# A change to a kernel

A Trainium2 kernel in Tile for eight cores. Each change is traced through the code before it is run; then its result is given, and at the end why.

## The inputs

From the reference program:

~~~python
D_MODEL = 1024
BATCH = 1
SEQ = 256
DEPTH = 2
DEC_BATCH = 1
DEC_SEQ = 256
PAST_LEN = 128
HY_WIDTH = D_MODEL // 2
HY_ORDER = 2
FILT_EMB = 33
FILT_BANDS = (FILT_EMB - 1) // 2
FILT_HIDDEN = 64
DECAY_TARGET = 1e-2
FAST_DECAY_PCT = 0.3
SLOW_DECAY_PCT = 1.5
N_DIR = 2
HEAD_DIM = 64
N_Q_HEADS = (D_MODEL // 2) // HEAD_DIM
N_KV_HEADS = 2
GQA_GROUP = N_Q_HEADS // N_KV_HEADS
WINDOW = 128
BLOCK = 128
ROPE_THETA = 10000.0
ATTN_WIDTH = N_Q_HEADS * HEAD_DIM
KV_WIDTH = N_KV_HEADS * HEAD_DIM
HY_COLS = (HY_ORDER + 1) * HY_WIDTH
IN_COLS = HY_COLS + ATTN_WIDTH + 2 * KV_WIDTH + 2 * D_MODEL
SPLITS = (HY_COLS, HY_COLS + ATTN_WIDTH, HY_COLS + ATTN_WIDTH + KV_WIDTH,
          HY_COLS + ATTN_WIDTH + 2 * KV_WIDTH, HY_COLS + ATTN_WIDTH + 2 * KV_WIDTH + D_MODEL)
PEER_HEADS = 8
N_KEYS = 128
N_EXPERTS = N_KEYS * N_KEYS
PEER_TOPK = 16
PEER_QDIM = 256
PEER_HALF = PEER_QDIM // 2
PEER_CHUNK = 128
EPS = 1e-6
kernel_name = "hybrid_hyena_swa_peer_encoder"
~~~

The reference program's inputs, by name, type and shape, before any split over the cores:

~~~text
x_prompt: bfloat16 [1, 256, 1024]
x_sample: bfloat16 [1, 256, 1024]
c_prompt: bfloat16 [1, 1024]
c_sample: bfloat16 [1, 1024]
w_mod: bfloat16 [2, 1024, 6144]
b_mod: bfloat16 [2, 6144]
g_norm1: bfloat16 [2, 1024]
g_norm2: bfloat16 [2, 1024]
w_in: bfloat16 [2, 1024, 4352]
conv_w: bfloat16 [2, 3, 1536]
conv_b: bfloat16 [2, 1536]
f_w1: bfloat16 [2, 33, 64]
f_b1: bfloat16 [2, 64]
f_freq: bfloat16 [2, 64]
f_w2: bfloat16 [2, 64, 64]
f_b2: bfloat16 [2, 64]
f_w3: bfloat16 [2, 64, 2048]
f_bias: bfloat16 [2, 2, 512]
q_gain: bfloat16 [2, 64]
k_gain: bfloat16 [2, 64]
sink: bfloat16 [2, 8]
w_pa: bfloat16 [2, 512, 1024]
w_pb: bfloat16 [2, 512, 1024]
w_out: bfloat16 [2, 1024, 1024]
peer_wq: bfloat16 [2, 1024, 2048]
peer_k1: bfloat16 [2, 128, 128]
peer_k2: bfloat16 [2, 128, 128]
peer_u: bfloat16 [2, 16384, 1024]
peer_v: bfloat16 [2, 16384, 1024]
~~~

## The kernel

This version passes the check below. Parts that the changes do not touch are left out, as marked.

~~~python
import math
import numpy as np
import concourse.bass as bass
from concourse import mybir
from concourse.kernels.custom_comms.mesh import tile_mesh_allgather_device, tile_mesh_alltoall_device
F32, F16, BF16, F32R = mybir.dt.float32, mybir.dt.float16, mybir.dt.bfloat16, mybir.dt.float32r
U32, I32 = mybir.dt.uint32, mybir.dt.int32
ALU = mybir.AluOpType
ACT = mybir.ActivationFunctionType
AX = mybir.AxisListType
RG = [list(range(8))]
CORES = ("core_a", "core_b", "hbm")
NEG = -1.0e30
YS = 64.0
def input_shard_spec():
    return {
        "w_mod": (None, None, CORES),
        "b_mod": (None, CORES),
        "peer_u": (None, CORES, None),
        "peer_v": (None, CORES, None),
    }
def _round11(a):
    b = a.astype(np.float32).view(np.uint32)
    return ((b + np.uint32(0x800)) & np.uint32(0xFFFFF000)).view(np.float32)
# ... lines 25 to 52 left out
def kernel(tc, ins, outs):
    nc = tc.nc
    V, S, G, PE, SY = nc.vector, nc.scalar, nc.gpsimd, nc.tensor, nc.sync
# ... lines 56 to 63 left out
    with tc.sbuf_pool(name="cst", bufs=1) as cst, tc.sbuf_pool(name="wts", bufs=1) as wts, \
# ... lines 65 to 67 left out
        def bank(pool, name, dt=F32):
            return pool.tile([128, 512 if dt == F32 else 1024], dt, name=name, tag=pool.name)
        def gate(dst, src):
            G.tensor_copy(dst, src.to_broadcast(list(dst.shape)))
        rowsC = cst.tile([16, 128], BF16, name="rowsC")
        SY.dma_start(out=rowsC[0:8, :], in_=ins["c_prompt"][0, :].rearrange("(k p) -> k p", p=128))
        S.dma_start(out=rowsC[8:16, :], in_=ins["c_sample"][0, :].rearrange("(k p) -> k p", p=128))
        idf = cst.tile([128, 128], F32, name="idf")
        SY.dma_start(out=idf[:], in_=d_id[:, :])
        xt = act.tile([128, 4, 1024], BF16, name="xt", tag="s3")
        SY.dma_start(out=xt[:, 0:2, :], in_=ins["x_prompt"][0].rearrange("(i p) d -> p i d", p=128))
        S.dma_start(out=xt[:, 2:4, :], in_=ins["x_sample"][0].rearrange("(i p) d -> p i d", p=128))
        rowsA = cst.tile([44, 128], BF16, name="rowsA")
        G.dma_start(out=rowsA[0:12, :], in_=ins["b_mod"][:, :].rearrange("l (i p) -> (l i) p", p=128))
        G.dma_start(out=rowsA[12:28, :], in_=ins["g_norm1"][:, :].rearrange("l (k p) -> (l k) p", p=128))
        G.dma_start(out=rowsA[28:44, :], in_=ins["g_norm2"][:, :].rearrange("l (k p) -> (l k) p", p=128))
        wm = [None, None]
        def load_wm(l, after=None):
            wm[l] = wts.tile([128, 8, 768], BF16, name=f"wm{l}", tag="w16", bufs=3)
            if after is not None:
                gate(wm[l][0:1, 0:8:4, 0], after)
            for k in range(2):
                (S if l == 0 and k else SY).dma_start(out=wm[l][:, 4 * k:4 * k + 4, :], in_=ins["w_mod"][l, 512 * k:512 * k + 512, :].rearrange("(kt p) n -> p kt n", p=128))
        load_wm(0)
        rowsB = cst.tile([30, 64], BF16, name="rowsB")
# ... lines 93 to 100 left out
        def load_win(l, parts, n, after=None, eng=None):
            if win[l] is None:
                win[l] = wts.tile([128, 8, 640], BF16, name=f"win{l}", tag="w16", bufs=3)
            w = win[l]
            nk = 8 // n
            for hk in parts:
                ks = slice(nk * hk, nk * hk + nk)
                if after is not None:
                    (eng or G).tensor_copy(w[0:1, nk * hk, 0:640:64], after.to_broadcast([1, 10]))
                src = ins["w_in"][l].rearrange("(kt p) n -> p kt n", p=128)[:, ks]
                cols = [(0, 64, pid * 64), (192, 64, pid * 64 + 1536), (256, 64, sown * 64 + 2048), (320, 64, sown * 64 + 2176), (64, 64, pid * 64 + 512), (128, 64, pid * 64 + 1024),
                        (384, 128, pid * 128 + 2304), (512, 128, pid * 128 + 3328)]
                for o, n, c in cols:
                    SY.dma_start(out=w[:, ks, o:o + n], in_=src[:, :, bass.ds(c, n)])
        modall = cst.tile([128, 2, 48, 2], F32, name="modall")
        load_win(0, (0,), 2)
        idb = cst.tile([128, 128], BF16, name="idb")
        idh = cst.tile([128, 128], F16, name="idh")
        V.tensor_copy(idb[:], idf[:])
        V.tensor_copy(idh[:], idf[:])
        ones = cst.tile([128, 128], F32, name="ones")
        V.memset(ones[:], 1.0)
        eps = cst.tile([128, 1], F32, name="eps")
        V.memset(eps[:], 1e-6)
        mhalf = cst.tile([128, 8], F32, name="mhalf")
        V.memset(mhalf[:], -0.5)
        pC = psC.tile([128, 16], BF16, name="pC", tag="psC")
        PE.transpose(pC[:], rowsC[:], idb[0:16, 0:16])
        sig = cst.tile([128, 16], F32, name="sig")
        S.activation(sig[:], pC[:], ACT.Sigmoid)
        S.activation(tmp.tile([1, 1], F32, name="dum", bufs=1)[:], sig[0:1, 0:1], ACT.Sqrt, bias=eps[0:1], scale=0.0)
        sil = cst.tile([128, 2, 8], F32, name="sil")
        V.tensor_mul(sil[:].rearrange("p s k -> p (s k)"), sig[:], pC[:])
        silT = cst.tile([128, 8, 4], F16, name="silT")
        V.tensor_copy(silT[:, :, 0:2], sil[:].rearrange("p s k -> p k s"))
        V.tensor_sub(silT[:, :, 2:4], sil[:].rearrange("p s k -> p k s"), silT[:, :, 0:2])
        ss = cst.tile([128, 4], F32, name="ss")
        junk = tmp.tile([128, 1024], BF16, name="junk", tag="t2k")
        junk2 = tmp.tile([128, 1024], BF16, name="junk2", tag="t2k")
# ... lines 140 to 145 left out
        modown = cst.tile([128, 2, 6, 8], F32, name="modown")
        A1 = cst.tile([128, 2, 8, 2], F32, name="A1")
        A1o = cst.tile([128, 2, 8], F32, name="A1o")
        A2o = cst.tile([128, 2, 8], F32, name="A2o")
        prmB = cst.tile([128, 30], F32, name="prmB")
        def mod_stage(l):
            pm = psB.tile([128, 6, 4], F32, name="pm", tag="psB")
# ... lines 153 to 157 left out
            ms = tmp.tile([128, 6, 2], F32, name="ms", bufs=1)
# ... lines 159 to 163 left out
        def mod_gather(l, ms):
            tile_mesh_allgather_device(tc, modall[:, l, :, :].rearrange("p (r i) s -> p r (i s)", r=8), ms[:].rearrange("p i s -> p (i s)"), "R p f -> S p R f", replica_groups=RG)
        def mod_finish(l):
            g1 = prm[:, 12 + 8 * l:20 + 8 * l]
            g2 = prm[:, 28 + 8 * l:36 + 8 * l]
            for s in range(2):
                V.scalar_tensor_tensor(A1[:, l, :, s], mod5[:, l, 1, :, s], 1.0, g1, ALU.add, ALU.mult)
            V.tensor_copy(modown[:, l], mod5[:, l, :, :, bass.ds(sown, 1)].rearrange("p j k s -> p j (k s)"))
            V.scalar_tensor_tensor(A1o[:, l], modown[:, l, 1], 1.0, g1, ALU.add, ALU.mult)
            V.scalar_tensor_tensor(A2o[:, l], modown[:, l, 4], 1.0, g2, ALU.add, ALU.mult)
        rr = cst.tile([128, 4], F32, name="rr")
        S.activation(rr[:], ss[:], ACT.Sqrt, bias=eps[:], scale=1.0 / 1024)
        V.reciprocal(rr[:], rr[:])
        pA = psC.tile([128, 44], BF16, name="pA", tag="psC")
        V.tensor_copy(pA[0:1, 0:2], junk2[0:1, 0:2])
        PE.transpose(pA[:], rowsA[:], idb[0:44, 0:44])
        prm = cst.tile([128, 44], F32, name="prm")
        V.tensor_copy(prm[:], pA[:])
        mod_gather(0, mod_stage(0))
        dhi = act.tile([128, 4, 128], F16, name="dhi", tag="mg")
        dlo = act.tile([128, 4, 128], F16, name="dlo", tag="mlo")
# ... lines 185 to 187 left out
        xh2 = [act.tile([128, 4, 512], F32, name="xh", tag=t) for t in ("s2", "s4")]
# ... lines 189 to 196 left out
        load_win(0, (1,), 2, modall[0:1, 0, 0, 0:1])
        mod_finish(0)
        hhi = act.tile([128, 8, 512], F16, name="hhi", tag="hall")
        hlo = act.tile([128, 8, 512], F16, name="hlo", tag="s1")
        for k in range(8):
            h32 = xh2[k // 4][:, k % 4]
            for s in range(2):
                sv = lambda t: t.rearrange("p (h s x) -> p s h x", h=2, s=2)[:, s]
                V.tensor_scalar(sv(h32), sv(h32), A1[:, 0, k, s:s + 1], mod5[:, 0, 0, k, s:s + 1], ALU.mult, ALU.add)
            S.copy(hhi[:, k], h32)
            (V if k % 3 == 2 else G).tensor_sub(hlo[:, k], h32, hhi[:, k])
        big = cst.tile([128, 2816], F32, name="big")
        gate(big[0:1, 0:1], modall[0:1, 0, 0, 0:1])
# ... lines 210 to 214 left out
        zT = cst.tile([33, 256], F32, name="zT")
        SY.dma_start(out=zT[:], in_=d_z[:, :])
        dec = cst.tile([128, 2, 2, 64], F32, name="dec")
        for k in range(2):
            SY.dma_start(out=dec[:, k], in_=d_dec[128 * k:128 * k + 128, :, bass.ds(pid * 64, 64)])
        pB = psC.tile([64, 30], BF16, name="pB", tag="psC")
# ... lines 221 to 226 left out
        F = wts.tile([128, 2048], F32, name="F", tag="ut", bufs=4)
        fb = tmp.tile([1, 2, 2, 64], BF16, name="fb", bufs=1)
        def filter_net():
            w12 = tmp.tile([128, 192], BF16, name="w12", bufs=1)
# ... lines 231 to 234 left out
            w3 = tmp.tile([128, 4, 64], BF16, name="w3", bufs=1)
            SY.dma_start(out=w3[:], in_=ins["f_w3"][:, :, :].rearrange("l k (g n) -> (l k) g n", g=4)[:, :, bass.ds(pid * 64, 64)])
            SY.dma_start(out=fb[:], in_=ins["f_bias"][:, :, bass.ds(pid * 64, 64)].unsqueeze(0))
            w12f = tmp.tile([128, 192], F32, name="w12f", bufs=1)
# ... lines 239 to 241 left out
            fc = tmp.tile([128, 3], F32, name="fc", bufs=1)
# ... lines 243 to 245 left out
            for st in range(2):
                ps = [psB.tile([128, 256], F32, name="pf", tag="psB") for _ in range(1 + st)]
                for l in range(2):
                    o = ps[l * st][64 * l:64 * l + 64]
                    if st == 0:
                        PE.matmul(o, lhsT=w12f[0:33, 64 * l:64 * l + 64], rhs=zT[:], start=True, stop=True)
                    else:
                        q = slice(64 * l, 64 * l + 64)
                        PE.matmul(o, lhsT=w12f[q, 128:192], rhs=F[q, 256:512], start=True, stop=True)
                for l in range(1 + st):
                    q = slice(64 * l, 64 * l + 64) if st else slice(0, 128)
# ... lines 257 to 262 left out
        def filters(l):
            q = slice(64 * l, 64 * l + 64)
            if l == 0:
                SY.dma_start(out=big[:], in_=d_big[:, :])
            hf = psB.tile([128, 2, 4, 64], F32, name="hf", tag="psB")
            for t in range(2):
                PE.matmul(hf[:, t].rearrange("p g n -> p (g n)"), lhsT=F[q, 512 + 128 * t:640 + 128 * t].bitcast(F32R), rhs=F[q, 0:256].bitcast(F32R), start=True, stop=True)
            hs = F[:, 1280:1792].rearrange("p (t g n) -> p t g n", t=2, g=4)
            for o in range(2):
                V.tensor_mul(hs[:, :, 2 * o:2 * o + 2, :], hf[:, :, 2 * o:2 * o + 2, :], dec[:])
            Pt = F[:, 768:1024].bitcast(F32R).rearrange("p (t o n) -> p t o n", t=2, o=2)
            Mt = F[:, 1024:1280].bitcast(F32R).rearrange("p (t o n) -> p t o n", t=2, o=2)
            hv = hs.rearrange("p t (o d) n -> p t o d n", o=2)
            V.tensor_add(hv[0:1, 0, :, 0], hv[0:1, 0, :, 0], fb[:, l])
            (V if l else G).tensor_add(Pt, hv[:, :, :, 0], hv[:, :, :, 1])
            (V if l else G).tensor_sub(Mt, hv[:, :, :, 0], hv[:, :, :, 1])
        def filters_fd(l, hold=None):
            Pt = F[:, 768:1024].bitcast(F32R).rearrange("p (t o n) -> p t o n", t=2, o=2)
            Mt = F[:, 1024:1280].bitcast(F32R).rearrange("p (t o n) -> p t o n", t=2, o=2)
            Hre[l] = cst.tile([128, 2, 4, 64], F32, name="Hre")
            Him[l] = cst.tile([128, 2, 4, 64], F32, name="Him")
            pH = psB.tile([128, 4, 2, 64], F32, name="pH", tag="psB")
            if hold is not None:
                V.tensor_copy(pH[0:1, 0, 0, 0:1], hold)
            for m in range(4):
                src = Pt if m < 2 else Mt
# ... lines 289 to 293 left out
        self32 = tmp.tile([128, 4, 64], F32, name="self32", tag="t2k")
# ... lines 295 to 300 left out
        sink = [cst.tile([128, 1], F32, name=f"sink{l}") for l in range(2)]
        kT = [cst.tile([128, 2, 128], BF16, name=f"kT{l}") for l in range(2)]
        def small(l):
            gb = tmp.tile([128, 2, 64], BF16, name="gb", bufs=1)
            if l == 0:
                gate(gb[0:1, :, 0], hhi[0:1, 2, 0:1])
            for k, nm in enumerate(("q_gain", "k_gain")):
                SY.dma_start(out=gb[:, k, :], in_=ins[nm][l:l + 1, :].to_broadcast([128, 64]))
            sb = tmp.tile([128, 1], BF16, name="sb", bufs=1)
            SY.dma_start(out=sb[:], in_=ins["sink"][l:l + 1, bass.ds(pid, 1)].to_broadcast([128, 1]))
            kk = tmp.tile([128, 2, 128], BF16, name="kk", bufs=1)
            if l == 0:
                gate(kk[0:1, :, 0], hhi[0:1, 2, 0:1])
            for k, nm in enumerate(("peer_k1", "peer_k2")):
                SY.dma_start(out=kk[:, k, :], in_=ins[nm][l])
            gq = tmp.tile([128, 2, 64], F32, name="gq", bufs=1)
            V.tensor_scalar(gq[:, 0], gb[:, 0], 0.125, None, ALU.mult)
            V.tensor_copy(gq[:, 1], gb[:, 1])
            rope[l] = cst.tile([128, 2, 2, 2, 64], F32, name="rope", tag="rope")
            for c, tb in enumerate((rcos, rsin)):
                for a in range(2):
                    (V if l else G).tensor_mul(rope[l][:, c, :, a], tb, gq[:, a].unsqueeze(1).to_broadcast([128, 2, 64]))
            V.tensor_copy(sink[l][:], sb[:])
            p = psC.tile([128, 2, 128], BF16, name="pk", tag="psC")
            for k in range(2):
                PE.transpose(p[:, k], kk[:, k], idb[:])
            V.tensor_copy(kT[l][:], p[:])
        small(0)
        iotx = cst.tile([128, 128, 16], F16, name="iotx")
        gate(iotx[0:1, 0, 0:1], hhi[0:1, 7, 0:1])
        G.iota(iotx[:], pattern=[[1, 128], [0, 16]], base=0, channel_multiplier=0, allow_small_or_imprecise_dtypes=True)
        xT = [act.tile([128, 8, 64], F32, name=f"xT{i}") for i in range(2)]
        sel = cst.tile([128, 4, 64], BF16, name="sel")
        V.tensor_copy(sel[:], self32[:])
        p = psC.tile([128, 512], F32, name="pxT", tag="psC")
# ... lines 336 to 338 left out
        V.tensor_copy(xT[0][:].rearrange("p k t -> p (k t)"), p[:])
        uT = [None] * 4
        vt = [None] * 4
        def load_un(l, c, after=None, dst=None):
            uns = []
            for q in range(2):
                un = tmp.tile([128, 2, 1024], BF16, name="un", tag="un", bufs=2) if dst is None else dst[:, 2 * q:2 * q + 2]
                if after is not None:
                    gate(un[0:1, 0, 0:1], after)
                SY.dma_start(out=un[:] if dst is None else un, in_=ins["peer_u"][l, 512 * c + 256 * q:512 * c + 256 * q + 256, :].rearrange("(j p) d -> p j d", p=128))
                uns.append(un)
            return uns
        def load_u(l, c, after=None, hold=None, onact=False, uns=None, hold2=None):
            uns = uns or load_un(l, c, after)
            t = wts.tile([128, 8, 512], BF16, name="uT", tag="ut", bufs=4)
            for q in range(2):
                for k in range(0, 8, 4):
                    p = psC.tile([128, 4, 256], BF16, name="pu", tag="psC")
                    if hold is not None:
                        V.tensor_copy(p[0:1, 0, 0:2], hold)
                        hold = None
                    if q and hold2 is not None:
                        V.tensor_copy(p[0:1, 0, 0:2], hold2)
                    for i in range(4):
                        for j in range(2):
                            PE.transpose(p[:, i, 128 * j:128 * j + 128], uns[q][:, j, 128 * (k + i):128 * (k + i) + 128], idb[:])
                    (S.copy if k or q or onact else V.tensor_copy)(t[:, k:k + 4, 256 * q:256 * q + 256], p[:])
            uT[c] = t
        def load_v(l, c, after=None):
            t = wts.tile([128, 16, 256], BF16, name="vt", tag="ut", bufs=4)
            if after is not None:
                G.tensor_copy(t[0:1, 0, 0:1], after)
            SY.dma_start(out=t[:], in_=ins["peer_v"][l, :, 256 * c:256 * c + 256].rearrange("(j p) d -> p j d", p=128))
            vt[c] = t
        W = {}
        def load_wab(l, after=None):
            wab = wts.tile([128, 8, 1024], BF16, name="wab", tag="w16", bufs=3)
            if after is not None:
                gate(wab[0:1, 0, 0:1], after)
                gate(wab[64:65, 0, 0:1], after)
            SY.dma_start(out=wab[0:64], in_=ins["w_pa"][l].rearrange("(r p) d -> p r d", p=64))
            SY.dma_start(out=wab[64:128], in_=ins["w_pb"][l].rearrange("(r p) d -> p r d", p=64))
            W.setdefault(l, [None, None, [None, None]])[0] = wab
        def load_wo(l, after=None):
            wo = wts.tile([128, 8, 1024], BF16, name="wo", tag="w16", bufs=3)
            W[l][1] = wo
            if after is None:
                wo_part(l, 0, 8)
        def wo_part(l, k0, k1, after=None):
            wo = W[l][1]
            if after is not None:
                gate(wo[0:1, k0, 0:1], after)
            SY.dma_start(out=wo[:, k0:k1, :], in_=ins["w_out"][l].rearrange("(k p) d -> p k d", p=128)[:, k0:k1, :])
        def load_wq(l, h, after=None):
            t = wts.tile([128, 8, 1024], BF16, name="wq", tag="w16", bufs=3)
            if after is not None:
                gate(t[0:1, 0, 0:1024:512], after)
            for hh in range(2):
                c0 = 1024 * hh + 512 * h
                SY.dma_start(out=t[:, :, 512 * hh:512 * hh + 512], in_=ins["peer_wq"][l, :, c0:c0 + 512].rearrange("(k p) d -> p k d", p=128))
            W[l][2][h] = t
        def sumsq(pn, x, k0, kn, t0, tn, first, last, vec=False):
            sq = tmp.tile([128, kn, tn], F32, name="sq", tag="t2k")
            xs = x[:, k0:k0 + kn, t0:t0 + tn]
            if vec:
                V.tensor_mul(sq[:], xs, xs)
            else:
                S.activation(sq[:], xs, ACT.Square)
            sr = tmp.tile([128, tn], F32, name="sqr", bufs=3)
            V.tensor_reduce(sr[:], sq[:].rearrange("p k t -> p t k"), axis=AX.X, op=ALU.add)
            PE.matmul(pn[:], lhsT=ones[:], rhs=sr[:], start=first, stop=last)
            return sr[0:1, 0:1]
        def norm_fin(pn, x, t0, tn, Ao, Bo, hi, parts=1):
            h = tmp.tile([128, 8, tn], F32, name="h", tag="t2k")
            V.tensor_mul(h[:], x[:, :, t0:t0 + tn], Ao.unsqueeze(2).to_broadcast([128, 8, tn]))
            r = tmp.tile([128, tn], F32, name="r")
            S.activation(r[:], pn[:], ACT.Sqrt, bias=eps[:], scale=1.0 / 1024)
            V.reciprocal(r[:], r[:])
            n = 8 // parts
            for k in range(0, 8, n):
                V.tensor_mul(h[:, k:k + n], h[:, k:k + n], r[:].unsqueeze(1).to_broadcast([128, n, tn]))
                V.tensor_add(hi[:, k:k + n], h[:, k:k + n], Bo[:, k:k + n].unsqueeze(2).to_broadcast([128, n, tn]))
        def mixer(l, hs):
            w = win[l]
            nh = len(hs)
            send = act.tile([128, 512], F16, name="send", tag="send")
            gsend = act.tile([128, 8, 2, 64], F16, name="gsend", tag="gsend")
            m3 = act.tile([128, 3072], F32, name="m3", tag="s3")
            m2 = act.tile([128, 2048], F32, name="m2", tag="s2")
            def proj_seq(p, o):
                if l == 0:
                    for a, h in enumerate(hs):
                        for k in range(8):
                            for s in range(2):
                                rh = h[:, k].rearrange("p (h s r t) -> p s h r t", h=2, s=2, r=4)[:, s]
                                PE.matmul(p[64 * s:64 * s + 64].rearrange("p (r h t) -> p h r t", r=4, h=2), lhsT=w[:, k, o:o + 64], rhs=rh, start=a == 0 and k == 0, stop=a == nh - 1 and k == 7)
                    return
                for hf in range(2):
                    for k in range(8):
                        for s in range(2):
                            ov = p[64 * s:64 * s + 64].rearrange("p (r h t) -> p h r t", r=4, h=2)[:, hf]
                            PE.matmul(ov, lhsT=w[:, k, o:o + 64], rhs=hs[0][:, hf, 4 * s:4 * s + 4, k, :], start=k == 0 and hf == 0, stop=k == 7 and hf == 1)
            def conv(p, g):
                c = m3[:, 256 * g:256 * g + 256]
                r0 = 8 * g
                w3 = [prmB[:, r0 + 3 * l + j:r0 + 3 * l + j + 1] for j in range(3)]
                S.activation(c, p, ACT.Identity, bias=prmB[:, r0 + 6 + l:r0 + 7 + l], scale=w3[1])
                V.scalar_tensor_tensor(c[:, 1:], p[:, :-1], w3[0], c[:, 1:], ALU.mult, ALU.add)
                V.scalar_tensor_tensor(c[:, :-1], p[:, 1:], w3[2], c[:, :-1], ALU.mult, ALU.add)
                return c
            def totime(c, o, dt=F32):
                p = psB.tile([128, 2, 128], F32, name="pvx", tag="psB")
                for t in range(2):
                    PE.transpose(p[:, t], c[:, 128 * t:128 * t + 128], idf[:])
                v = m3[:, o:o + 256].bitcast(dt).rearrange("p (t c) -> p t c", t=2)
                S.copy(v, p[:])
                return v
            def dft(v):
                U = psB.tile([128, 4, 128], F32, name="U", tag="psB")
                for m in range(4):
                    for t in range(2):
                        PE.matmul(U[:, m], lhsT=ffwd[:, t, 128 * m:128 * m + 128], rhs=v[:, t], start=t == 0, stop=t == 1)
                return U
            def prod(U, o):
                U = U[:].rearrange("p m (s c) -> p m s c", s=2)
                a = m3[:, 2304:2816].rearrange("p (m s c) -> p m s c", m=4, s=2)
                b = act.tile([128, 4, 2, 64], F32, name="fb2", tag="x2a")
                V.tensor_mul(a, U, Hre[l][:, o].unsqueeze(2).to_broadcast([128, 4, 2, 64]))
                V.tensor_mul(b[:], U, Him[l][:, o].unsqueeze(2).to_broadcast([128, 4, 2, 64]))
                Y = m3[:, 1280 + 512 * o:1792 + 512 * o].bitcast(F32R).rearrange("p (m s c) -> p m s c", m=4, s=2)
                V.tensor_sub(Y[:, 0:2], a[:, 0:2], b[:, 2:4])
                V.tensor_add(Y[:, 2:4], a[:, 2:4], b[:, 0:2])
                return Y
            z0 = psA.tile([128, 512], F32, name="z0", tag="psA")
            proj_seq(z0[:, 0:256], 0)
            c0 = conv(z0[:, 0:256], 0)
            if l == 0:
                hq = hs
            else:
                hr = act.tile([128, 2, 8, 256], F16, name="hr", tag="s4")
                for hf in range(2):
                    (V if hf else G).tensor_copy(hr[:, hf].rearrange("p k (r t) -> p k r t", r=8), hs[0][:, hf].rearrange("p r k t -> p k r t"))
                hq = [hr]
            pq = [psA.tile([128, 2, 192], F32, name="pq", tag="psA") for _ in range(2)]
            if l:
                for s in range(2):
                    V.tensor_copy(pq[s][0:1, 0, 0:1], held[3])
            for hf in range(2):
                for s in range(2):
                    for a, h in enumerate(hq):
                        for k in range(8):
                            lw = h[:, k, 256 * hf + 128 * s:256 * hf + 128 * s + 128] if l == 0 else h[:, hf, k, 128 * s:128 * s + 128]
                            PE.matmul(pq[s][:, hf, :], lhsT=lw, rhs=w[:, k, 192:384], start=a == 0 and k == 0, stop=a == nh - 1 and k == 7)
            z1 = psA.tile([128, 512], F32, name="z1", tag="psA")
            sq = act.tile([128, 2, 2, 128], F32, name="sq2", tag="x2b")
            vv = act.tile([128, 4, 64], F16, name="vv")
            cc = m2[:, 0:512].rearrange("p (s h a) -> p s h a", s=2, h=2)
            ss2 = m2[:, 512:1024].rearrange("p (s h a) -> p s h a", s=2, h=2)
# ... lines 497 to 502 left out
            sr = tmp.tile([128, 8], F32, name="sr", bufs=1)
            ry = tmp.tile([128, 8], F32, name="ry", bufs=1)
# ... lines 505 to 509 left out
            V.tensor_add(fl(qo, 0, 32), fl(cc, 0, 32), fl(ss2, 32, 64))
            V.tensor_add(fl(qo, 32, 64), fl(cc, 32, 64), fl(ss2, 0, 32))
            V.tensor_mul(fl(qo, 0, 64), fl(qo, 0, 64), ry[:].unsqueeze(2).to_broadcast([128, 8, 64]))
            v0 = totime(c0, 768, F32R)
            proj_seq(z1[:, 0:256], 64)
            proj_seq(z1[:, 256:512], 128)
            c1 = conv(z1[:, 0:256], 1)
            c2 = conv(z1[:, 256:512], 2)
            U0 = dft(v0)
            pt = psA.tile([128, 2, 2, 128], F32, name="pqt", tag="psA")
            for a in range(2):
                for hf in range(2):
# ... lines 522 to 527 left out
            psc = [psA.tile([128, 2, 256], F32, name="psc", tag="psA") for _ in range(2)]
            for hf in range(2):
                for s in range(2):
                    q = slice(64 * s, 64 * s + 64)
                    PE.matmul(psc[s][:, hf], lhsT=qT[q, 128 * hf:128 * hf + 128], rhs=kT_[q, :], start=True, stop=True)
            sm = act.tile([128, 1024], F32, name="sm", tag="s4")[:].rearrange("p (i k) -> p i k", i=4)
            mx = tmp.tile([128, 4], F32, name="mx")
            nm = tmp.tile([128, 4], F32, name="nm")
            for i in range(4):
# ... lines 537 to 539 left out
            sk = tmp.tile([128, 4], F32, name="sk")
            den = tmp.tile([128, 4], F32, name="den")
            pes = [act.tile([128, 2, 256], F16, name="pe", tag=t) for t in ("mg", "mlo")]
            for i in range(4):
                S.activation(pes[i // 2][:, i % 2], sm[:, i], ACT.Exp, bias=nm[:, i:i + 1], accum_out=den[:, i:i + 1])
            S.activation(sk[:], nm[:], ACT.Exp, bias=sink[l][:])
            V.tensor_add(den[:], den[:], sk[:])
            V.reciprocal(den[:], den[:])
            dg = act.tile([128, 4, 128], F16, name="dg", tag="hi")
            for i in range(4):
                V.tensor_scalar(dg[:, i], idh[:], den[:, i:i + 1], None, ALU.mult)
            pT = act.tile([128, 2, 2, 256], F16, name="pT", tag="x2b")
            for s in range(2):
                ppT = psA.tile([128, 2, 256], F32, name="ppT", tag="psA")
                for hf in range(2):
                    for k in range(2):
                        PE.matmul(ppT[:, k, 128 * hf:128 * hf + 128], lhsT=pes[s][:, hf, 128 * k:128 * k + 128], rhs=dg[:, 2 * s + hf], start=True, stop=True)
                (V.tensor_copy if s else S.copy)(pT[:, s], ppT[:])
            po = psA.tile([128, 2, 256], F32, name="po", tag="psA")
# ... lines 559 to 564 left out
            Y = prod(U0, 0)
            v1 = totime(c1, 1024)
            pc = psB.tile([128, 2, 128], F32, name="pc", tag="psB")
            for t in range(2):
                for m in range(4):
                    PE.matmul(pc[:, t], lhsT=finv[:, m, 128 * t:128 * t + 128], rhs=Y[:, m].rearrange("p s c -> p (s c)"), start=m == 0, stop=m == 3)
            zz = m3[:, 2816:3072].bitcast(F32R).rearrange("p (t c) -> p t c", t=2)
            V.tensor_mul(zz, pc[:], v1)
            Y = prod(dft(zz), 1)
            py = psB.tile([128, 256], F32, name="py", tag="psB")
# ... lines 575 to 577 left out
            for s in range(2):
                q = slice(64 * s, 64 * s + 64)
                V.scalar_tensor_tensor(send[0:64, 256 * s:256 * s + 256], py[q], 1.0 / YS, c2[q], ALU.mult, ALU.mult)
            pgs = []
            for a in range(2):
                p = psC.tile([128, 512], F32, name="pg", tag="psC")
                if l:
                    V.tensor_copy(p[0:1, 0:1], hs[0][0:1, 1, 0, 0, 0:1])
                for hf in range(2):
                    for k in range(8):
                        rh = hs[0][:, k, 256 * hf:256 * hf + 256] if l == 0 else hs[0][:, hf, :, k, :]
                        PE.matmul(p[:, 256 * hf:256 * hf + 256] if l == 0 else p[:, 256 * hf:256 * hf + 256].rearrange("p (r t) -> p r t", r=8), lhsT=w[:, k, 384 + 128 * a:512 + 128 * a], rhs=rh, start=k == 0, stop=k == 7)
                pgs.append(p)
# ... lines 591 to 593 left out
            grec = act.tile([128, 8, 2, 64], F16, name="grec")
            tile_mesh_alltoall_device(tc, grec[:].rearrange("p r a t -> p r (a t)"), gsend[:].rearrange("p r a t -> p r (a t)"), replica_groups=RG)
            S.activation(tmp.tile([1, 1], F32, name="dum", bufs=1)[:], send[64:65, 511:512], ACT.Sqrt, bias=eps[64:65], scale=0.0)
            rec = act.tile([128, 8, 64], F16, name="rec")
            tile_mesh_alltoall_device(tc, rec[:], send[:].rearrange("p (r t) -> p r t", r=8), replica_groups=RG)
            return grec, rec, den
        def merge(l, x, grec, rec, xo):
            wab, wo, _ = W[l]
            mg = act.tile([128, 8, 64], F16, name="mg", tag="mg")
            for h in range(2):
                pa = psA.tile([128, 4, 64], F32, name="ppa", tag="psA")
                pb = psA.tile([128, 4, 64], F32, name="ppb", tag="psA")
                for d in range(4):
                    for r in range(8):
                        for p, q in ((pa, 0), (pb, 64)):
                            PE.matmul(p[:, d], lhsT=wab[q:q + 64, r, 512 * h + 128 * d:512 * h + 128 * d + 128], rhs=rec[q:q + 64, r, :], start=r == 0, stop=r == 7)
                ds = slice(4 * h, 4 * h + 4)
                t12 = tmp.tile([128, 2, 4, 64], F32, name="t12", tag="t2k")
                t1, t2 = t12[:, 0], t12[:, 1]
                V.scalar_tensor_tensor(t1, grec[:, ds, 0], 1.0, pa[:], ALU.add, ALU.mult)
                V.scalar_tensor_tensor(t2, grec[:, ds, 1], 1.0, pb[:], ALU.add, ALU.mult)
                V.scalar_tensor_tensor(mg[:, ds], t1, YS, t2, ALU.mult, ALU.add)
                held[2] = mg[0:1, 7 if l == 0 else 0, 0:2]
            pms = [psA.tile([128, 4, 64], F32, name="pmx", tag="psA") for _ in range(2)]
            for dh in range(2):
                for m in (mg,):
                    for k in range(4):
                        for d in range(4):
                            PE.matmul(pms[dh][:, d], lhsT=wo[:, k, 512 * dh + 128 * d:512 * dh + 128 * d + 128], rhs=m[:, k], start=k == 0 and d == 0, stop=False)
            pn = psB.tile([128, 64], F32, name="pn2", tag="psB")
            for dh in range(2):
                for m in (mg,):
                    for k in range(4, 8):
                        for d in range(4):
                            PE.matmul(pms[dh][:, d], lhsT=wo[:, k, 512 * dh + 128 * d:512 * dh + 128 * d + 128], rhs=m[:, k], start=False, stop=k == 7 and d == 3)
                ds = slice(4 * dh, 4 * dh + 4)
                t3 = tmp.tile([128, 4, 64], F32, name="t3", tag=("fl1", "fl2")[dh], bufs=1)
                V.scalar_tensor_tensor(t3[:], pms[dh][:], 0.5, modown[:, l, 2, ds].unsqueeze(2).to_broadcast([128, 4, 64]), ALU.mult, ALU.mult)
                V.tensor_add(xo[:, ds], x[:, ds], t3[:])
                sumsq(pn, xo, 4 * dh, 4, 0, 64, dh == 0, dh == 1, dh == 1)
            return pn
        def route(l, hi, ga, between):
            wq = W[l][2]
            qh = act.tile([128, 16, 64], F16, name="qh", tag="x2a")
            v16 = act.tile([128, 2, 4, 16], F32, name="v16")
            x16 = act.tile([128, 2, 4, 16], U32, name="x16")
            cand = act.tile([128, 4, 80], F32, name="cand")
            vs = act.tile([128, 4, 16], F32, name="vs")
            ps16 = act.tile([128, 4, 16], U32, name="ps16")
            eft = act.tile([128, 3, 64], F16, name="eft")
            pS = [None, None]
            def qpart(b, hh):
                p = psA.tile([128, 4, 64], F32, name="pqq", tag="psA")
                for k0 in (0, 4):
                    for i in range(4):
                        for k in range(k0, k0 + 4):
                            PE.matmul(p[:, i], lhsT=wq[b][:, k, 128 * (4 * hh + i):128 * (4 * hh + i) + 128], rhs=hi[:, k], start=k == 0 and i == 0, stop=k == 7 and i == 3)
                o = 8 * b + 4 * hh
                S.copy(qh[:, o:o + 4], p[:])
            def spart(b, hh):
                if hh == 0:
                    pS[b] = psB.tile([128, 2, 2, 128], F32, name="pS", tag="psB")
                for hd in range(2):
                    for j in range(2):
                        i = 8 * b + 4 * hh + 2 * hd + j
                        o = pS[b][64 * hh:64 * hh + 64, hd, j]
                        PE.matmul(o, lhsT=qh[:, i], rhs=kT[l][:, j], start=True, stop=True)
            def topk(b):
                for hd in range(2):
                    for j in range(2):
# ... lines 664 to 668 left out
                        t = tmp.tile([128, 128], F32, name="mr")
# ... lines 670 to 678 left out
                for h in range(2 * b, 2 * b + 2):
                    V.max(vs[:, h, 0:8], cand[:, h])
                    V.max_index(ps16[:, h, 0:8], vs[:, h, 0:8], cand[:, h])
                    t = tmp.tile([128, 80], F32, name="mr2")
# ... lines 683 to 685 left out
            def decode(b):
                hb = slice(2 * b, 2 * b + 2)
                pf = tmp.tile([128, 32], F32, name="pf32")
                V.tensor_copy(pf[:], ps16[:, hb].rearrange("p h k -> p (h k)"))
                f = tmp.tile([128, 32], F32, name="f")
                V.tensor_scalar(f[:], pf[:], -3.5, 0.125, ALU.add, ALU.mult)
                V.tensor_scalar(f[:], f[:], 12582912.0, 12582912.0, ALU.add, ALU.subtract)
                r8 = tmp.tile([128, 32], F32, name="r8")
                V.scalar_tensor_tensor(r8[:], f[:], -8.0, pf[:], ALU.mult, ALU.add)
                V.tensor_scalar(pf[:], r8[:], 8.0, None, ALU.add)
                ab = tmp.tile([128, 2, 2, 16], F16, name="ab")
                u = tmp.tile([128, 2, 32], F32, name="u")
# ... lines 698 to 704 left out
                xf = tmp.tile([128, 2, 2, 16], F16, name="xf")
                V.tensor_copy(xf[:], x16[:, :, hb])
                for j in range(2):
                    oh = tmp.tile([128, 16, 2, 16], F16, name="oh", tag=("fl1", "fl2")[j], bufs=1)
# ... lines 709 to 731 left out
            lr = wts.tile([128, 4, 2048], F16, name="lr", tag="w16", bufs=3)
# ... lines 733 to 736 left out
            ge = tmp.tile([128, 4, 16], F32, name="ge", bufs=1)
# ... lines 738 to 740 left out
            gd = tmp.tile([128, 4, 16], F32, name="gd", bufs=1)
# ... lines 742 to 744 left out
            gs = tmp.tile([128, 4], F32, name="gs")
# ... lines 746 to 748 left out
            pp = psB.tile([128, 3, 64], F32, name="pslot", tag="psB")
# ... lines 750 to 754 left out
            cw = tmp.tile([128, 64], F32, name="cw", bufs=1)
            V.tensor_scalar(cw[:], pp[:, 0], -7.5, 1.0 / 16, ALU.add, ALU.mult)
            sl = act.tile([128, 4, 64], F16, name="sl")
# ... lines 758 to 761 left out
        def gates(l, sl, lr):
            gsd = act.tile([128, 3, 2048], F16, name="gsd", tag="s3")
            grv = [act.tile([128, 2, 2048], F16, name="grv", tag=t) for t in ("s2", "s4")]
            out = []
            for q in range(4):
                tk = slice(16 * q, 16 * q + 16)
                L = lr[:, 2 * (q % 2)].rearrange("p (e t) -> p e t", t=16)
                R = lr[:, 2 * (q % 2) + 1].rearrange("p (c j t) -> p c j t", c=8, j=16)
                V.tensor_tensor(L, iotx[:], sl[:, 2, tk].unsqueeze(1).to_broadcast([128, 128, 16]), ALU.is_equal)
                rc = tmp.tile([128, 8, 16], F16, name="rc")
                rj = tmp.tile([128, 16, 16], F16, name="rj", bufs=1)
# ... lines 773 to 779 left out
                for t0 in range(0, 16, 4):
                    p = psB.tile([128, 4, 128], F32, name="pG", tag="psB")
# ... lines 782 to 784 left out
                gr = grv[q // 2][:, q % 2]
                tile_mesh_alltoall_device(tc, gr.rearrange("p (r f) -> p r f", r=8), gq.rearrange("p (r f) -> p r f", r=8), replica_groups=RG)
                out.append(gr.rearrange("p (r j t) -> p r j t", r=8, j=16))
            return out, [g[:] for g in grv]
        def experts(ga, hall, js):
            for j in js:
                p = bank(psA, "pAe")
                for k in range(8):
                    PE.matmul(p[:], lhsT=uT[j // 4][:, k, 128 * (j % 4):128 * (j % 4) + 128], rhs=hall[:, :, k, :], start=k == 0, stop=k == 7)
                S.activation(ga[:, j], p[:], ACT.Gelu)
        def combine(l, ga, grv, grvt, x, xo, finish):
            tick = None
            for hf in range(2):
                for j0 in range(0, 12, 4):
                    for q in (2 * hf, 2 * hf + 1):
                        gv = ga[:, j0:j0 + 4].rearrange("p j (r t) -> p j r t", r=8)[:, :, :, 16 * q:16 * q + 16]
                        V.tensor_mul(gv, gv, grv[q][:, :, j0:j0 + 4, :].rearrange("p r j t -> p j r t"))
                for j in range(12, 16):
                    gv = ga[:, j].rearrange("p (r t) -> p r t", r=8)[:, :, 32 * hf:32 * hf + 32].rearrange("p r (q t) -> p r q t", q=2)
                    V.tensor_mul(gv, gv, grvt[hf].rearrange("p q (r j t) -> p r j q t", r=8, j=16)[:, :, j])
                if l == 0 and hf == 0:
                    S.activation(tmp.tile([1, 1], F32, name="dum", bufs=1)[:], ga[0:1, 15, 0:1], ACT.Sqrt, bias=eps[0:1], scale=0.0)
                t0 = 32 * hf
                pieces = ((0, 4), (4, 4)) if hf == 0 else ((0, 4), (4, 2), (6, 2))
                pn = psB.tile([128, 32], F32, name="pn", tag="psB") if l == 0 else None
                for pi, (d0, dn) in enumerate(pieces):
                    ys = act.tile([128, 8, dn, 32], F16, name="ys", tag=(("gsend", "grec"), ("gsend", "send", "rec"))[hf][pi])
                    for i in range(0, dn, 2):
                        p = psA.tile([128, 2, 256], F32, name="pY", tag="psA")
                        if hf == 1 and pi == 1 and i == 0:
                            V.tensor_copy(p[0:1, 0, 0:1], tick)
                        for a in range(2):
                            d = d0 + i + a
                            for j in range(16):
                                PE.matmul(p[:, a], lhsT=vt[d // 2][:, j, 128 * (d % 2):128 * (d % 2) + 128], rhs=ga[:, j].rearrange("p (r t) -> p r t", r=8)[:, :, t0:t0 + 32], start=j == 0, stop=j == 15)
                        S.copy(ys[:, :, i:i + 2, :].rearrange("p r a t -> p a r t"), p[:].rearrange("p a (r t) -> p a r t", r=8))
                    yr = act.tile([128, 8, dn, 32], F16, name="yr", tag="mg" if pi == 2 else ("x2a", "x2b")[(pi + hf) % 2])
                    tile_mesh_alltoall_device(tc, yr[:].rearrange("p r a t -> p r (a t)"), ys[:].rearrange("p r a t -> p r (a t)"), replica_groups=RG)
                    if pi == 2 and l:
                        finish(hf, None, 0, 6)
                    if l == 0 and hf == 0 and pi == 0:
                        load_wab(1, yr[0:1, 0, 0, 0:1])
                        load_wo(1, 0)
                    if l == 0 and hf == 0 and pi == 1:
                        wo_part(1, 0, 6, yr[0:1, 0, 0, 0:1])
                    yt = tmp.tile([128, dn, 32], F32, name="yt")
# ... lines 831 to 833 left out
                    if l == 0:
                        held[3] = sumsq(pn, xo, d0, dn, t0, 32, pi == 0, pi == len(pieces) - 1, True)
                with tc.high_priority():
                    tick = finish(hf, pn, *((6, 8) if l == 1 and hf == 1 else ()))
        hs = [hhi, hlo]
        held = [None] * 4
        ms1 = []
        for l in range(2):
            if l == 0:
                un00 = load_un(0, 0, hhi[0:1, 0, 0:1])
                load_wm(1, hhi[0:1, 3, 0:1])
                load_wab(0)
            if l:
                load_u(1, 0, None, held[0], True)
            grec, rec, den = mixer(l, hs)
            if l == 0:
                load_wo(0)
                load_wq(0, 0, rec[0:1, 0, 0:1])
                load_u(0, 0, uns=un00)
                filters(1)
                small(1)
            else:
                load_u(1, 1, None, held[1], True, load_un(1, 1, hs[0][0:1, 1, 0, 0, 0:1]))
                us = act.tile([128, 4, 1024], BF16, name="us", tag="s1")
                un12 = load_un(1, 2, hs[0][0:1, 1, 0, 0, 0:1], us)
            if l:
                load_wq(l, 0, rec[0:1, 0, 0:1])
            pn = merge(l, xT[0], grec, rec, xT[1])
            load_wq(l, 1)
            if l == 0:
                filters_fd(1, held[2][:, 0:1])
            hi = act.tile([128, 8, 64], F16, name="h2", tag="hi")
            norm_fin(pn, xT[1], 0, 64, A2o[:, l], modown[:, l, 3], hi, 2)
            hall = act.tile([128, 8, 8, 64], F16, name="h2all", tag="hall")
            tile_mesh_allgather_device(tc, hall[:].rearrange("p r k t -> p r (k t)"), hi[:].rearrange("p k t -> p (k t)"), "R p f -> S p R f", replica_groups=RG)
            if l:
                load_u(1, 2, None, held[2], True, un12, hi[0:1, 0, 0:2])
            ga = act.tile([128, 16, 512], F16, name="ga", tag="s1")
            if l == 0:
                mod_gather(1, ms1[0])
            def first_half():
                experts(ga, hall, range(4))
                if l == 0:
                    load_u(0, 1, None, held[2])
                experts(ga, hall, range(4, 8))
            sl, lr = route(l, hi, ga, first_half)
            if l == 0:
                load_u(0, 2, hall[0:1, 0, 0, 0:1], ga[0:1, 1, 0:2], True)
                load_u(0, 3, None, None, True)
            else:
                load_u(1, 3, hall[0:1, 0, 0, 0:1], ga[0:1, 1, 0:2], True)
            if l == 0:
                mod_finish(1)
            grv, grvt = gates(l, sl, lr)
            experts(ga, hall, range(8, 16))
            for c in range(4):
                load_v(l, c, None if c < 2 else (grv[1], grv[3])[c - 2][0:1, 0, 0, 0:1])
            if l == 0:
                nxt = act.tile([128, 2, 8, 8, 32], F16, name="h1all", tag="hall")
                def finish(hf, pn):
                    hi = act.tile([128, 8, 32], F16, name="h1", tag="hi")
                    norm_fin(pn, xT[0], 32 * hf, 32, A1o[:, 1], modown[:, 1, 0], hi)
                    tile_mesh_allgather_device(tc, nxt[:, hf].rearrange("p r k t -> p r (k t)"), hi[:].rearrange("p k t -> p (k t)"), "R p f -> S p R f", replica_groups=RG)
                    if hf == 1:
                        wo_part(1, 6, 8, nxt[0:1, 1, 0, 0, 0:1])
                    held[hf] = hi[0:1, 0, 0:2]
                    return pn[0:1, 0:1]
            else:
                def finish(hf, pn, d0=0, d1=8):
                    n = d1 - d0
                    xb = tmp.tile([128, n, 32], BF16, name="xb", bufs=1)
                    V.tensor_copy(xb[:], xT[0][:, d0:d1, 32 * hf:32 * hf + 32])
                    p = psC.tile([32, n, 128], BF16, name="pout", tag="psC")
                    for k in range(n):
                        PE.transpose(p[:, k], xb[:, k], idb[:])
                    xs = tmp.tile([32, n * 128], BF16, name="xs", tag="t2k")
                    S.copy(xs[:], p[:].rearrange("p k d -> p (k d)"))
                    xg = wts.tile([32, 8, n * 128], BF16, name="xg", tag="w16", bufs=3)
# ... lines 912 to 914 left out
                    return xb[0:1, 0, 0:1]
            combine(l, ga, grv, grvt, xT[1], xT[0], finish)
            if l == 0:
                hs = [nxt]
~~~

## The check

Each version is built for the chip and then run in the instruction-level simulator with its race detector on. The run must end, and the outputs must be finite and agree with the reference within bounds. A version can fail by a data race, a semaphore race, a deadlock, NaN or inf, wrong values, a read of memory that it has not written, or a refusal by the build. The simulator fills memory that was never written with NaN and refuses most reads of bytes that still belong to an earlier tile. Tile gives a tile its slot at its first write; tiles of one tag take their slots in the order in which the code first writes them, while other ready work may be reordered; a deadlock over slots is found when the kernel is built.

## Change 1, to the kernel above

~~~diff
--- before.py
+++ after.py
@@ -197,7 +197,8 @@
         load_win(0, (1,), 2, modall[0:1, 0, 0, 0:1])
         mod_finish(0)
         hhi = act.tile([128, 8, 512], F16, name="hhi", tag="hall")
-        hlo = act.tile([128, 8, 512], F16, name="hlo", tag="s1")
+        s1 = act.tile([128, 8192], F16, name="s1", tag="s1")
+        hlo = s1[:, 0:4096].rearrange("p (k t) -> p k t", k=8)
         for k in range(8):
             h32 = xh2[k // 4][:, k % 4]
             for s in range(2):
@@ -314,8 +315,8 @@
             for k, nm in enumerate(("peer_k1", "peer_k2")):
                 SY.dma_start(out=kk[:, k, :], in_=ins[nm][l])
             gq = tmp.tile([128, 2, 64], F32, name="gq", bufs=1)
-            V.tensor_scalar(gq[:, 0], gb[:, 0], 0.125, None, ALU.mult)
-            V.tensor_copy(gq[:, 1], gb[:, 1])
+            (V if l else G).tensor_scalar(gq[:, 0], gb[:, 0], 0.125, None, ALU.mult)
+            (V if l else G).tensor_copy(gq[:, 1], gb[:, 1])
             rope[l] = cst.tile([128, 2, 2, 2, 64], F32, name="rope", tag="rope")
             for c, tb in enumerate((rcos, rsin)):
                 for a in range(2):
@@ -348,17 +349,15 @@
                 SY.dma_start(out=un[:] if dst is None else un, in_=ins["peer_u"][l, 512 * c + 256 * q:512 * c + 256 * q + 256, :].rearrange("(j p) d -> p j d", p=128))
                 uns.append(un)
             return uns
-        def load_u(l, c, after=None, hold=None, onact=False, uns=None, hold2=None):
+        def load_u(l, c, after=None, hold=None, onact=False, uns=None, qs=(0, 1)):
             uns = uns or load_un(l, c, after)
-            t = wts.tile([128, 8, 512], BF16, name="uT", tag="ut", bufs=4)
-            for q in range(2):
+            t = wts.tile([128, 8, 512], BF16, name="uT", tag="ut", bufs=4) if qs[0] == 0 else uT[c]
+            for q in qs:
                 for k in range(0, 8, 4):
                     p = psC.tile([128, 4, 256], BF16, name="pu", tag="psC")
                     if hold is not None:
                         V.tensor_copy(p[0:1, 0, 0:2], hold)
                         hold = None
-                    if q and hold2 is not None:
-                        V.tensor_copy(p[0:1, 0, 0:2], hold2)
                     for i in range(4):
                         for j in range(2):
                             PE.transpose(p[:, i, 128 * j:128 * j + 128], uns[q][:, j, 128 * (k + i):128 * (k + i) + 128], idb[:])
@@ -418,12 +417,13 @@
             for k in range(0, 8, n):
                 V.tensor_mul(h[:, k:k + n], h[:, k:k + n], r[:].unsqueeze(1).to_broadcast([128, n, tn]))
                 V.tensor_add(hi[:, k:k + n], h[:, k:k + n], Bo[:, k:k + n].unsqueeze(2).to_broadcast([128, n, tn]))
-        def mixer(l, hs):
+        def mixer(l, hs, s1):
             w = win[l]
             nh = len(hs)
             send = act.tile([128, 512], F16, name="send", tag="send")
             gsend = act.tile([128, 8, 2, 64], F16, name="gsend", tag="gsend")
             m3 = act.tile([128, 3072], F32, name="m3", tag="s3")
+            mc = s1[:, 4096:6656].bitcast(F32)
             m2 = act.tile([128, 2048], F32, name="m2", tag="s2")
             def proj_seq(p, o):
                 if l == 0:
@@ -439,7 +439,7 @@
                             ov = p[64 * s:64 * s + 64].rearrange("p (r h t) -> p h r t", r=4, h=2)[:, hf]
                             PE.matmul(ov, lhsT=w[:, k, o:o + 64], rhs=hs[0][:, hf, 4 * s:4 * s + 4, k, :], start=k == 0 and hf == 0, stop=k == 7 and hf == 1)
             def conv(p, g):
-                c = m3[:, 256 * g:256 * g + 256]
+                c = mc[:, 256 * g:256 * g + 256]
                 r0 = 8 * g
                 w3 = [prmB[:, r0 + 3 * l + j:r0 + 3 * l + j + 1] for j in range(3)]
                 S.activation(c, p, ACT.Identity, bias=prmB[:, r0 + 6 + l:r0 + 7 + l], scale=w3[1])
@@ -450,7 +450,7 @@
                 p = psB.tile([128, 2, 128], F32, name="pvx", tag="psB")
                 for t in range(2):
                     PE.transpose(p[:, t], c[:, 128 * t:128 * t + 128], idf[:])
-                v = m3[:, o:o + 256].bitcast(dt).rearrange("p (t c) -> p t c", t=2)
+                v = mc[:, o:o + 256].bitcast(dt).rearrange("p (t c) -> p t c", t=2)
                 S.copy(v, p[:])
                 return v
             def dft(v):
@@ -490,6 +490,8 @@
                             lw = h[:, k, 256 * hf + 128 * s:256 * hf + 128 * s + 128] if l == 0 else h[:, hf, k, 128 * s:128 * s + 128]
                             PE.matmul(pq[s][:, hf, :], lhsT=lw, rhs=w[:, k, 192:384], start=a == 0 and k == 0, stop=a == nh - 1 and k == 7)
             z1 = psA.tile([128, 512], F32, name="z1", tag="psA")
+            proj_seq(z1[:, 0:256], 64)
+            proj_seq(z1[:, 256:512], 128)
             sq = act.tile([128, 2, 2, 128], F32, name="sq2", tag="x2b")
             vv = act.tile([128, 4, 64], F16, name="vv")
             cc = m2[:, 0:512].rearrange("p (s h a) -> p s h a", s=2, h=2)
@@ -510,12 +512,6 @@
             V.tensor_add(fl(qo, 0, 32), fl(cc, 0, 32), fl(ss2, 32, 64))
             V.tensor_add(fl(qo, 32, 64), fl(cc, 32, 64), fl(ss2, 0, 32))
             V.tensor_mul(fl(qo, 0, 64), fl(qo, 0, 64), ry[:].unsqueeze(2).to_broadcast([128, 8, 64]))
-            v0 = totime(c0, 768, F32R)
-            proj_seq(z1[:, 0:256], 64)
-            proj_seq(z1[:, 256:512], 128)
-            c1 = conv(z1[:, 0:256], 1)
-            c2 = conv(z1[:, 256:512], 2)
-            U0 = dft(v0)
             pt = psA.tile([128, 2, 2, 128], F32, name="pqt", tag="psA")
             for a in range(2):
                 for hf in range(2):
@@ -530,6 +526,10 @@
                 for s in range(2):
                     q = slice(64 * s, 64 * s + 64)
                     PE.matmul(psc[s][:, hf], lhsT=qT[q, 128 * hf:128 * hf + 128], rhs=kT_[q, :], start=True, stop=True)
+            v0 = totime(c0, 768, F32R)
+            c1 = conv(z1[:, 0:256], 1)
+            c2 = conv(z1[:, 256:512], 2)
+            U0 = dft(v0)
             sm = act.tile([128, 1024], F32, name="sm", tag="s4")[:].rearrange("p (i k) -> p i k", i=4)
             mx = tmp.tile([128, 4], F32, name="mx")
             nm = tmp.tile([128, 4], F32, name="nm")
@@ -845,7 +845,8 @@
                 load_wab(0)
             if l:
                 load_u(1, 0, None, held[0], True)
-            grec, rec, den = mixer(l, hs)
+                s1 = act.tile([128, 8192], BF16, name="s1", tag="s1")
+            grec, rec, den = mixer(l, hs, s1)
             if l == 0:
                 load_wo(0)
                 load_wq(0, 0, rec[0:1, 0, 0:1])
@@ -853,9 +854,8 @@
                 filters(1)
                 small(1)
             else:
-                load_u(1, 1, None, held[1], True, load_un(1, 1, hs[0][0:1, 1, 0, 0, 0:1]))
-                us = act.tile([128, 4, 1024], BF16, name="us", tag="s1")
-                un12 = load_un(1, 2, hs[0][0:1, 1, 0, 0, 0:1], us)
+                load_u(1, 1, None, held[1], True, load_un(1, 1, hs[0][0:1, 1, 0, 0, 0:1], s1[:, 0:4096].rearrange("p (q d) -> p q d", q=4)))
+                un12 = load_un(1, 2, hs[0][0:1, 1, 0, 0, 0:1])
             if l:
                 load_wq(l, 0, rec[0:1, 0, 0:1])
             pn = merge(l, xT[0], grec, rec, xT[1])
@@ -867,7 +867,7 @@
             hall = act.tile([128, 8, 8, 64], F16, name="h2all", tag="hall")
             tile_mesh_allgather_device(tc, hall[:].rearrange("p r k t -> p r (k t)"), hi[:].rearrange("p k t -> p (k t)"), "R p f -> S p R f", replica_groups=RG)
             if l:
-                load_u(1, 2, None, held[2], True, un12, hi[0:1, 0, 0:2])
+                load_u(1, 2, None, held[2], True, un12, (0,))
             ga = act.tile([128, 16, 512], F16, name="ga", tag="s1")
             if l == 0:
                 mod_gather(1, ms1[0])
@@ -881,6 +881,7 @@
                 load_u(0, 2, hall[0:1, 0, 0, 0:1], ga[0:1, 1, 0:2], True)
                 load_u(0, 3, None, None, True)
             else:
+                load_u(1, 2, None, ga[0:1, 0, 0:2], True, un12, (1,))
                 load_u(1, 3, hall[0:1, 0, 0, 0:1], ga[0:1, 1, 0:2], True)
             if l == 0:
                 mod_finish(1)
~~~

### Trace

1. The diff, hunk by hunk.
 - a: `hlo` becomes a view of a new `s1` tile, [128, 8192] F16, tag "s1".
 - b: `gq` is written by G when l is 0.
 - c: `load_u` drops `hold2` and gains `qs`; `uT[c]` is reused when `qs[0]` is not 0.
 - d: `mixer` takes `s1`; `mc` is an F32 view of elements 4096:6656.
 - e, f: `conv` and `totime` write `mc` instead of `m3`.
 - g, h, i: the `z1` projections move before the q/k normalization; `v0`, `c1`, `c2` and `U0` move after `psc`.
 - j, k: at l=1 an `s1` BF16 tile is made; chunk 1 loads into it, and chunk 2 loads into "un" tiles.
 - l, m: chunk 2 is transposed in two calls, q=0 before `ga` and q=1 after `route`.

2. Hunk a, space and shape. 8192 F16 elements are 16384 bytes per partition. `ga` has the same tag at 16·512·2 = 16384 bytes, so the tag's maximum does not grow through these tiles. `hlo` is 4096 elements viewed [128, 8, 512]. The writer `tensor_sub(hlo[:, k], h32, hhi[:, k])` covers k=0, 3 and 7 as 0:512, 1536:2048 and 3584:4096. The readers `h[:, k]` and `h[:, k, 256 * hf + ...]` index an AP as they would the tile.

3. Hunk b. Is a PSUM operand handed to GpSimd? `gb` and `gq` are `tmp` tiles filled by DMA and by compute, so they are in SBUF. The scale 0.125 is exact. The next readers at l=0 are G's `tensor_mul` into `rope`. The Trainium skill's GPSIMD page warns that consecutive Pool instructions are no barrier between cores, but only for a read of partitions another core wrote; here every core reads its own 16 partitions, and Tile tracks the read-after-write besides. At l=1, V rewrites the single `gq` slot after its release. G's neighbours are the `gate` copies into `gb` and `kk`, and the G instructions need only the DMAs into `gb`.

4. Hunks d to f, byte ranges. 6656 − 4096 = 2560 two-byte elements, which is 1280 F32. `conv` uses 0:256, 256:512 and 512:768; `totime(c0, 768, F32R)` uses 768:1024; `totime(c1, 1024)` uses 1024:1280, ending exactly at the view's end. The byte start, 8192, is a multiple of 4. The row is 16384 bytes, a whole number of F32. Does the view overlap `hlo` or the chunk-1 load, both 0:4096? It begins at 4096, so no. The size-changing `bitcast` is a builder matter that the printed lines do not otherwise show; the geometry is sound.

5. Who writes F32R before `dft(v0)` reads it? `S.copy(v, p[:])` writes through the F32R view, so the rounding producer is kept. `prod` still uses `m3` 1280:2304 and 2304:2816, and `zz` uses 2816:3072, so no remaining printed reader expects c0, c1, c2, v0 or v1 in `m3`. The left-out lines of the mixer (497–502, 505–509, 522–527, 537–539, 559–564, 575–577, 591–593) are not judged.

6. Hunks g to i, PSUM. First writes in psA run z0, pq0, pq1, z1, pqt, psc0, psc1, ppT, with the printed order unchanged. Does the later `conv(z1)` hold a slot that something before it needs? The pool depth is left out. With four slots: pqt takes z0's, freed by `c0`; psc0 and psc1 take those of pq0 and pq1, freed once q, k and v are read out; ppT comes after `c1` and `c2` in the code. With three: z1 takes z0's, pqt takes one pq's, psc0 the other, psc1 takes pqt's once `qT` and `kT_` are written. Neither case waits on a later instruction.

7. Accumulation in `z1`. `proj_seq(z1[:, 0:256], 64)` finishes both quadrant pairs before `proj_seq(z1[:, 256:512], 128)` issues its start. The PSUM page says that a first matmul clears bits of the whole bank on the quadrants it writes, not data, and the first half is complete by then. At l=1 the hf=1 matmuls have no start; their columns find cleared bits and overwrite at k=0, then add. ScalarE and VectorE reads of that bank are ordered by Tile against the PE writes.

8. psB keeps its printed order: pvx, U, then pvx, pc, U, py. Moving the group past `psc` adds no psB tile between them. `sm` (tag "s4") is written after `psc` as before, and nothing moved reads "s4".

9. Hunk j: the "s1" chain is s1(0), ga(0), s1(1), ga(1). s1(0) is last read by `c2[q]` in `send`, before `merge`, so ga(0) can start. s1(1) is first written by `conv` of c0, which needs `nxt`, itself made after `combine`'s matmuls on ga(0). For ga(1), the readers of s1(1) are the mixer and the transposes of `load_u(1, 1, ...)`, both coded before the first `experts`. Does `load_u(1, 1)` depend on ga(1)? Its hold is `held[1]`, from l=0's `finish`. No cycle.

10. Hunk k: chunk 1's view is [128, 4, 1024] BF16; q=0 takes rows 0:2 and q=1 rows 2:4, each matching a 256-row DMA. `gate(un[0:1, 0, 0:1], after)` touches the same bytes before the DMA, which Tile orders. Chunk 2 takes the two "un" slots after `load_u(1, 0)` releases them.

11. Hunks l and m. Call one, `qs=(0,)`: a fresh `uT`, columns 0:256, both k groups, `uT[2]` set. Call two, `qs=(1,)`: `uT[c]` is that tile, columns 256:512. `uns` is a non-empty list, so no reload. Is any reader between them? `experts(range(8))` reads `uT[0]` and `uT[1]`; `uT[2]` is first read by `experts(ga, hall, range(8, 16))`, after call two. The hold `ga[0:1, 0, 0:2]` is written by experts j=0 in `first_half`, passed to `route` as `between`; the inside of `route` is partly left out, but `load_u(1, 3)` already holds on `ga[0:1, 1, 0:2]` from there.

12. Slots for chunk 3: its first "un" needs un12[0], released by call one, and its second un12[1], released by call two, coded before it. The psC tiles of call two precede those of chunk 3 in the code, and "ut" first writes keep the order chunk 2, chunk 3, `vt`. The hold copy is two BF16 elements into PSUM, a count the PSUM page gives as landing right, and transposes overwrite it. No caller still passes `hold2`.

13. Weighing. No printed line yields a cycle, an unwritten read or a wrong value. The riskiest new access is the F32 `mc` view inside the half-precision `s1`; it is closed by `mc = s1[:, 4096:6656].bitcast(F32)` holding exactly 1280 floats beyond the 0:4096 users. The residual doubt is the build's view of that cast and of `tensor_scalar` on G. The forecast is a pass.

Verdict before the run: it passes the check (chance of passing: 80 in 100).

### Result

The version passed the check.

## Why change 1 passed

A near version deadlocked:

~~~text
concourse.bass_interp.DeadlockException: Deadlock detected!
Tile ga_3251 (needed by I-3422, InstActivation from kernel.py::794) is waiting for a slot of tag 's1' of pool 'act' (bufs=1); all of that tag's slots are held by s1_2585.
Tile pAe_3453 (needed by I-3454, InstMatmult from kernel.py::793) is waiting for a slot of tag 'psA' of pool 'psA' (bufs=4); all of that tag's slots are held by pAe_3413, pAe_3423, pAe_3433, pAe_3443.
If the tiles on a line above must be live at the same time, raise bufs= for their tag or give some of them another tag.
[cut]
~~~

From that version to this one:

~~~diff
--- before.py
+++ after.py
@@ -491,4 +491,6 @@
                             PE.matmul(pq[s][:, hf, :], lhsT=lw, rhs=w[:, k, 192:384], start=a == 0 and k == 0, stop=a == nh - 1 and k == 7)
             z1 = psA.tile([128, 512], F32, name="z1", tag="psA")
+            proj_seq(z1[:, 0:256], 64)
+            proj_seq(z1[:, 256:512], 128)
             sq = act.tile([128, 2, 2, 128], F32, name="sq2", tag="x2b")
             vv = act.tile([128, 4, 64], F16, name="vv")
@@ -526,6 +528,4 @@
                     PE.matmul(psc[s][:, hf], lhsT=qT[q, 128 * hf:128 * hf + 128], rhs=kT_[q, :], start=True, stop=True)
             v0 = totime(c0, 768, F32R)
-            proj_seq(z1[:, 0:256], 64)
-            proj_seq(z1[:, 256:512], 128)
             c1 = conv(z1[:, 0:256], 1)
             c2 = conv(z1[:, 256:512], 2)
@@ -855,6 +855,6 @@
                 small(1)
             else:
-                load_u(1, 1, None, held[1], True, load_un(1, 1, hs[0][0:1, 1, 0, 0, 0:1]))
-                un12 = load_un(1, 2, hs[0][0:1, 1, 0, 0, 0:1], s1[:, 0:4096].rearrange("p (q d) -> p q d", q=4))
+                load_u(1, 1, None, held[1], True, load_un(1, 1, hs[0][0:1, 1, 0, 0, 0:1], s1[:, 0:4096].rearrange("p (q d) -> p q d", q=4)))
+                un12 = load_un(1, 2, hs[0][0:1, 1, 0, 0, 0:1])
             if l:
                 load_wq(l, 0, rec[0:1, 0, 0:1])
~~~

The most fragile place is tag `s1` at layer 1. It has one slot (`bufs=1` in the message), taken first by `s1 = act.tile([128, 8192], BF16, name="s1", tag="s1")` and next by `ga`. `ga` cannot be written until every reader of `s1` is done.

In the passing version, `s1[:, 0:4096]` holds chunk 1 for `load_u(1, 1, None, held[1], True, ...)`. All its transposes are coded before `ga`, and their hold, `held[1]`, comes from layer 0. Chunk 2, whose half `qs=(1,)` is held on `ga[0:1, 0, 0:2]`, sits in "un" tiles that do not share `ga`'s slot.

The near version put chunk 2 in `s1`. `load_u(1, 2, None, ga[0:1, 0, 0:2], True, un12, (1,))` then read `s1` only after `ga` was written, while `ga` waited for `s1`. The message shows it: `ga_3251`, needed by the activation I-3422, waits on a slot held by `s1_2585`. With no Gelu able to write `ga`, four `pAe` tiles fill psA and a fifth waits. The check states that a tile gets its slot at its first write; that it must wait while an earlier tile of its tag still holds the slot is what the message shows. The moved `proj_seq` lines do not touch this cycle.

On a chip. No chip run of this version is shown, and a pass in the simulator leaves that open.

The trace in hindsight. The forecast was right. Step 9 decided it: the readers of the layer-1 `s1` are the mixer and `load_u(1, 1, ...)`, coded before the first `experts`, with hold `held[1]` from layer 0. Steps 10 to 12 placed chunk 2 in "un" tiles.



Step 6 did not know the psA depth and tried three and four; the message prints `bufs=4`, matching its first case. Step 5 set aside left-out mixer lines. The result settles, for the build and simulator, the F32 view of `s1` in step 4 and `tensor_scalar` on G from step 13.

To carry over. When a buffer shares a one-slot tag with a later tile, list every reader of the buffer, including transposes deferred by a new call, and check that none is held on a value written in that later tile.
